# A change to a kernel

A Trainium2 kernel in Tile for eight cores. Each change is traced through the code before it is run; then its result is given, and at the end why.

## The inputs

From the reference program:

~~~python
D_MODEL = 1024
BATCH = 1
SEQ = 128
DEPTH = 2
DEC_BATCH = 1
DEC_SEQ = 512
PAST_LEN = 256
GRID_W = 64
D_FF = 2816
FOUR_GROUPS = 4
FOUR_GROUP_DIM = 64
D_FOUR = FOUR_GROUPS * FOUR_GROUP_DIM
N_HEADS = 8
QK_NOPE = 64
QK_ROPE = 32
V_DIM = 64
Q_RANK = 384
KV_RANK = 256
N_BRANCH = 2
IN_W = D_FOUR + Q_RANK + KV_RANK + QK_ROPE + N_BRANCH * D_MODEL
N_MOD = 9
ROPE_BASE = 10000.0
EPS = 1e-6
Q_BLOCK = 128
kernel_name = "hybrid_fnet_mla_macaron_step"
_drawn_inputs = setup_float32
def setup_float32(seed: int = 0) -> dict:
    key = jax.random.key(0)
    ks = iter(jax.random.split(key, 40))
    def nrm(shape, scale=1.0):
        return jax.random.normal(next(ks), shape, jnp.float32) * scale
    def gain(shape):
        return 1.0 + 0.05 * jax.random.normal(next(ks), shape, jnp.float32)
    L, D = DEPTH, D_MODEL
    return {
        "x_prompt": nrm((BATCH, SEQ, D)),
        "x_sample": nrm((DEC_BATCH, DEC_SEQ, D)),
        "cache_ckv": nrm((DEC_BATCH, DEPTH, PAST_LEN, KV_RANK)),
        "cache_krope": nrm((DEC_BATCH, DEPTH, PAST_LEN, QK_ROPE)),
        "c": nrm((DEC_BATCH, D)),
        "c_ctx": nrm((D,)),
        "w_mod": nrm((L, D, N_MOD * D), 0.5 * D ** -0.5),
        "b_mod": nrm((L, N_MOD * D), 0.01),
        "norm_ffn1": gain((L, D)),
        "w_ffn1_gate": nrm((L, D, D_FF), D ** -0.5),
        "w_ffn1_up": nrm((L, D, D_FF), D ** -0.5),
        "w_ffn1_down": nrm((L, D_FF, D), D_FF ** -0.5),
        "norm_mix": gain((L, D)),
        "w_in": nrm((L, D, IN_W), D ** -0.5),
        "w_four": nrm((L, D_FOUR, D), D_FOUR ** -0.5),
        "q_norm": gain((L, Q_RANK)),
        "w_uq": nrm((L, Q_RANK, N_HEADS * (QK_NOPE + QK_ROPE)), Q_RANK ** -0.5),
        "kv_norm": gain((L, KV_RANK)),
        "w_ukv": nrm((L, KV_RANK, N_HEADS * (QK_NOPE + V_DIM)), KV_RANK ** -0.5),
        "w_attn_proj": nrm((L, N_HEADS * V_DIM, D), (N_HEADS * V_DIM) ** -0.5),
        "w_out": nrm((L, D, D), D ** -0.5),
        "norm_ffn2": gain((L, D)),
        "w_ffn2_gate": nrm((L, D, D_FF), D ** -0.5),
        "w_ffn2_up": nrm((L, D, D_FF), D ** -0.5),
        "w_ffn2_down": nrm((L, D_FF, D), D_FF ** -0.5),
        "final_norm": gain((D,)),
    }
def setup_float32(seed=0):
    import zlib
    import numpy as np
    out = dict(_drawn_inputs(seed))
    spreads = {}
    factors = {'cache_ckv': 7.291,
     'cache_krope': 8.0,
     'b_mod': 3.78,
     'norm_ffn1': 5.409,
     'q_norm': 8.0,
     'norm_ffn2': 5.074}
    for name, (base, spread) in spreads.items():
        noise = np.random.default_rng([zlib.crc32(name.encode()), seed]).standard_normal(out[name].shape)
        drawn = base * np.exp(spread * noise) if base else spread * noise
        out[name] = __import__('jax').numpy.asarray(drawn.astype(out[name].dtype))
    for name, factor in factors.items():
        out[name] = (out[name] * factor).astype(out[name].dtype)
    return out
def setup_inputs():
    return {k: jnp.asarray(v).astype(jnp.bfloat16) for k, v in setup_float32(0).items()}
~~~

## The kernel

This version passes the check below. Parts that the changes do not touch are left out, as marked.

~~~python
import itertools
import math
import numpy as np
import ml_dtypes
import concourse.bass as bass
import concourse.tile as tile
from concourse import mybir
BF = mybir.dt.bfloat16
F32 = mybir.dt.float32
F16 = mybir.dt.float16
I32 = mybir.dt.int32
AF = mybir.ActivationFunctionType
OP = mybir.AluOpType
# ... lines 14 to 39 left out
def _tables():
# ... lines 41 to 43 left out
    bd = np.zeros((128, 256))
# ... lines 45 to 67 left out
    rope = np.zeros((128, 512))
    rope[64:96] = np.cos(ang)
    rope[96:128] = np.sin(ang)
    rk = np.stack([rope[:, r * 64:(r + 1) * 64] for r in range(8)])
    ropeq = 96.0 ** -0.5 * rope.reshape(128, 8, 4, 16).transpose(0, 2, 1, 3).reshape(128, 512)
    return (bd.astype(np.float16), tok.reshape(8 * 80, 1024).astype(np.float16), ropeq.astype(np.float16),
            rk.reshape(8 * 128, 64).astype(np.float32), np.eye(128).astype(ml_dtypes.bfloat16))
CH = [(0, 0, 32), (0, 32, 32), (1, 64, 16)]
SCALE = 96.0 ** -0.5
def kernel(tc: tile.TileContext, ins: dict, outs: list) -> None:
# ... lines 78 to 84 left out
    V, A, T, SY = nc.vector, nc.scalar, nc.tensor, nc.sync
    ET = mybir.EngineType
    with tc.sbuf_pool(name="cst", bufs=1) as cst, tc.sbuf_pool(name="wts", bufs=1) as wts, \
            tc.sbuf_pool(name="act", bufs=1) as act, tc.sbuf_pool(name="wk", bufs=1) as wk, \
            tc.psum_pool(name="ps", bufs=1) as psp, \
            tc.manual_schedule(engines={ET.PE, ET.SP, ET.DVE, ET.Activation}):
        def ps(shape, dtype=F32):
            return psp.tile(shape, dtype, name="ps", tag="ps", bufs=6)
        def psf(shape, dtype=F32):
            return psp.tile(shape, dtype, name="psf", tag="psf", bufs=2)
        wz = cst.tile([128, 512], BF, name="wz")
        nc.vector.memset(wz[:], 0.0)
        def warm(n, cols=512):
            pw = psf([128, cols])
            for _ in range(n):
                T.matmul(pw[:], wz[:, 0:128], wz[:, 0:cols], start=True, stop=True)
        def sync_dep(a, b, why):
            tc.add_manual_dep(a.ins, b.ins.name, mybir.DependencyInfo(mybir.DependencyClass.Sync, mybir.DependencyReason.DATA), reason=why)
        chain = []
        gate_on = [None]
        INFLIGHT = 800 * 1024
        def load(out, in_):
            d = SY.dma_start(out=out, in_=in_)
            if gate_on[0] is not None:
                sync_dep(d, gate_on[0], "load after a collective's source")
# ... lines 110 to 112 left out
            for e, n in reversed(chain):
                total += n
                if total > INFLIGHT:
                    sync_dep(d, e, "bounded loads in flight")
                    break
            chain.append((d, size))
            return d
        ncol = [0]
        def collect(dst, src, rearrange=None, repeat=None):
            ncol[0] += 1
            with tc.collective(replica_groups=G8, shared_outs=[dst], sems=1, stream=ncol[0] % 2) as c:
                inc = c.remote_dma_broadcast_einops(dst, src, remote_sem=c.sems[0], rearrange=rearrange, repeat=repeat)
                c.wait_inc(c.sems[0], inc, acquire=[dst])
        def drain(*gens):
            gens = list(gens)
            while gens:
                for g in list(gens):
                    if next(g, StopIteration) is StopIteration:
                        gens.remove(g)
        def adv(g, n=1):
            for _ in range(n):
                next(g, None)
        ones = cst.tile([128, 128], BF, name="ones")
        V.memset(ones[:], 1.0)
        th = cst.tile([128, 2], F32, name="th")
        A.activation(th[:], ones[:, 0:2], AF.Tanh)
        cc = cst.tile([128, 2], BF, name="cc")
        SY.dma_start(out=cc[:, 0:1], in_=ins["c"][0].rearrange("(p o) -> p o", o=1))
        SY.dma_start(out=cc[:, 1:2], in_=ins["c_ctx"].rearrange("(p o) -> p o", o=1))
        wm0 = wts.tile([128, 2048], BF, name="wm0", tag="w4")
        for h in range(2):
            SY.dma_start(out=wm0[:, h * 1024:(h + 1) * 1024], in_=ins["w_mod"][0, :, h * 1024:(h + 1) * 1024])
        pid = A.partition_id()
        ident = cst.tile([128, 128], BF, name="ident")
        A.dma_start(out=ident[:], in_=id_d[:, :])
        xow = act.tile([80, 1024], BF, name="xow", tag="src1")
        A.dma_start(out=xow[0:64, :], in_=ins["x_sample"][0, bass.ds(pid * 64, 64), :])
        A.dma_start(out=xow[64:80, :], in_=ins["x_prompt"][0, bass.ds(pid * 16, 16), :])
        brow = cst.tile([72, 2, 128], BF, name="brow")
        SY.dma_start(out=brow[:], in_=ins["b_mod"].rearrange("l (j p) -> j l p", p=128))
        grow = cst.tile([66, 128], BF, name="grow")
        SY.dma_start(out=grow[0:16, :], in_=ins["norm_ffn1"].rearrange("l (m p) -> (l m) p", p=128))
        def load_gu(l, which, piece=None):
            wg = wts.tile([128, 8, FF], BF, name="wg", tag="wg", bufs=2)
            wu = wts.tile([128, 8, FF], BF, name="wu", tag="wu", bufs=2)
            for h in range(2):
                for t, nm in ((wg, "gate"), (wu, "up")):
# ... lines 160 to 164 left out
        def load_dn(l, which):
            wd = wts.tile([128, 3, 1024], BF, name="wd", tag="wd", bufs=2)
# ... lines 167 to 171 left out
        id16 = cst.tile([128, 128], F16, name="id16")
        kS = cst.tile([97, 768], F16, name="kS")
        qS = cst.tile([97, 512], F16, name="qS")
        kP = cst.tile([97, 128], F16, name="kP")
# ... lines 176 to 182 stand in the diff
        V.memset(kS[96:97, :], -1.0)
        V.memset(kP[96:97, :], -1.0)
        V.memset(vS[:, :, 64:65], 1.0)
        V.memset(krw[:, :, 0:64], 0.0)
        A.activation(th[:], cc[:], AF.Tanh, scale=0.5)
        V.scalar_tensor_tensor(th[:], th[:], 1.0, cc[:], op0=OP.add, op1=OP.mult)
        scb = cst.tile([128, 2], F16, name="scb")
        V.tensor_scalar(scb[:], th[:], 0.5, None, OP.mult)
        mod = [cst.tile([128, 72, 2], F32, name=f"mod{l}") for l in range(L)]
        bT = cst.tile([128, 2, 72], F32, name="bT")
        gT = cst.tile([128, 66], F32, name="gT")
        def mod_part(l, wm, j0, n, tag="big_b"):
            src = act.tile([128, n * 2], F32, name="modsrc", tag="modsrc")
# ... lines 196 to 198 left out
            cp = V.tensor_copy(src[:], pm[:].rearrange("p a b -> p (a b)"))
            dst = act.tile([128, 8, n * 2], F32, name="moddst", tag=tag)
            collect(dst[:], src[:], repeat="R p f -> S p R f")
            def fin():
                V.tensor_tensor(dst[:, 0:4, :], dst[:, 0:4, :], dst[:, 4:8, :], OP.add)
                V.tensor_tensor(dst[:, 0:2, :], dst[:, 0:2, :], dst[:, 2:4, :], OP.add)
                V.tensor_tensor(dst[:, 0, :], dst[:, 0, :], dst[:, 1, :], OP.add)
                V.tensor_tensor(mod[l][:, j0:j0 + n, :], dst[:, 0, :].rearrange("p (a b) -> p a b", b=2),
                                bT[:, l, j0:j0 + n].unsqueeze(2).to_broadcast([128, n, 2]), OP.add)
            return fin, cp
        mA, mg = {}, {}
        def mk_A(l, i):
            goff = i * 16 + l * 8
            t = cst.tile([128, 8, 2], F32, name=f"mA{l}{i}")
            V.scalar_tensor_tensor(t[:], mod[l][:, (3 * i + 1) * 8:(3 * i + 2) * 8, :], 1.0,
                                   gT[:, goff:goff + 8].unsqueeze(2).to_broadcast([128, 8, 2]),
                                   op0=OP.add, op1=OP.mult)
# ... lines 216 to 218 left out
        def mk_g(l, i):
            t = cst.tile([128, 8, 2], F32, name=f"mg{l}{i}")
            V.tensor_scalar(t[:], mod[l][:, (3 * i + 2) * 8:(3 * i + 3) * 8, :], 0.5 if i == 1 else 4.0, None, OP.mult)
            mg[l, i] = t
# ... lines 223 to 227 left out
        xS = cst.tile([128, 8, 64], F32, name="xS")
        xP = cst.tile([128, 8, 16], F32, name="xP")
# ... lines 230 to 232 left out
        pt = ps([128, 8, 80], BF)
# ... lines 234 to 237 left out
        def rsqrt_g(v, shape, tag, out):
            y = wk.tile(shape, F32, name="rs_y", tag=tag + "y")
            z = wk.tile(shape, F32, name="rs_z", tag=tag + "z")
            V.tensor_scalar(y[:].bitcast(I32), v.bitcast(I32), -0.5, MAGIC, OP.mult, OP.add)
            yield
            V.tensor_tensor(z[:], y[:], y[:], OP.mult)
            yield
            V.tensor_tensor(z[:], z[:], v, OP.mult)
            yield
            V.scalar_tensor_tensor(z[:], z[:], RA, z[:], op0=OP.add, op1=OP.mult)
            yield
            V.scalar_tensor_tensor(y[:], z[:], RB, y[:], op0=OP.add, op1=OP.mult)
# ... lines 250 to 256 stand in the diff
            s, c0, n = CH[ci]
            xs = xv(ci)
            sq = wk.tile([128, 8, n], BF, name="sq", tag=f"sq{ci}")
            A.activation(sq[:], xs, AF.Square, scale=math.sqrt(ALPHA / 1024))
# ... lines 261 to 266 stand in the diff
            yield
            res = []
            yield from rsqrt_g(pv[:], [128, n], f"rn{ci}", res)
            rb = res[0][:].unsqueeze(1).to_broadcast([128, 8, n])
            if i is None:
                V.tensor_tensor(out, t[:], rb, OP.mult)
            else:
                V.tensor_tensor(t[:], t[:], rb, OP.mult)
                yield
                st["last"] = V.tensor_tensor(out, t[:], sh(l, i)[:, :, s:s + 1].to_broadcast([128, 8, n]), OP.add)
# ... lines 277 to 279 left out
        st = {}
        def gather_g(l, i, ci, rhs):
            s, c0, n = CH[ci]
# ... lines 283 to 285 left out
            def done():
                collect(hg[:].rearrange("p r m t -> p r (m t)"), hs[:].rearrange("p m t -> p (m t)"), repeat="R p f -> S p R f")
# ... lines 288 to 290 left out
        def gu_fi(w, rhs, ci, fi, a_t, hook=None):
            N = 8 * CH[ci][2]
            f0, fn = FT[fi]
            pg = ps([128, N])
            pu = ps([128, N])
            for k in range(8):
                T.matmul(pg[0:fn, :], w[0][:, k, f0:f0 + fn], rhs[ci](k), start=k == 0, stop=k == 7)
            if hook is not None:
                adv(hook)
            for k in range(8):
                T.matmul(pu[0:fn, :], w[1][:, k, f0:f0 + fn], rhs[ci](k), start=k == 0, stop=k == 7)
            tg = wk.tile([128, N], F32, name="tg", tag="tg", bufs=2)
            A.activation(tg[0:fn, :], pg[0:fn, :], AF.Tanh, scale=0.5)
            V.scalar_tensor_tensor(tg[0:fn, :], tg[0:fn, :], 1.0, pg[0:fn, :], op0=OP.add, op1=OP.mult)
            V.scalar_tensor_tensor(a_t[0:fn, fi, :], tg[0:fn, :], 1.0 / 16, pu[0:fn, :], op0=OP.mult, op1=OP.mult)
        def ffn_down(w, gate, a_t, ci):
            s, c0, n = CH[ci]
            src = act.tile([128, 8, 8, n], F16, name="src", tag=f"src{ci}")
            for m in range(8):
                pd = ps([128, 8, n])
# ... lines 311 to 317 stand in the diff
            collect(dst[:].rearrange("p r m t -> p r (m t)"), src[:].rearrange("p r m t -> p r (m t)"),
                    rearrange="R P S F -> S P R F")
            return dst
        def ffn_sum(dst, ci):
            pr = ps([128, 8, CH[ci][2]])
# ... lines 323 to 333 stand in the diff
                adv(head2)
                if fi < 2:
                    adv(prep)
                if fi == 1:
                    mid2()
            drain(head2)
            d0 = ffn_down(w, mg[l, i], a[0], 0)
            d1 = ffn_down(w, mg[l, i], a[1], 1)
            drain(prep)
            ffn_sum(d0, 0)
# ... lines 344 to 350 stand in the diff
            n1 = nxt(1)
# ... lines 352 to 361 stand in the diff
                yield from nxt(2)
            return last()
        def load_mix_a(l):
            wuq = wts.tile([128, 3, 96], BF, name="wuq", tag="wuq")
            load(wuq[:], ins["w_uq"][l].rearrange("(k p) f -> p k f", p=128))
            wkv = wts.tile([128, 2, 128], BF, name="wkv", tag="wkv")
            load(wkv[:], ins["w_ukv"][l].rearrange("(k p) f -> p k f", p=128))
            cck = wts.tile([128, 2, 256], BF, name="cck", tag="cck")
            load(cck[:], ins["cache_ckv"][0, l].rearrange("(k p) f -> p k f", p=128))
            ckr = wts.tile([128, 2, 96], BF, name="ckr", tag="ckr")
            load(ckr[:, :, 64:96], ins["cache_krope"][0, l].rearrange("(k p) f -> p k f", p=128))
            w_s = wts.tile([128, 8, 928], BF, name="w_s", tag="w_s")
# ... lines 374 to 377 left out
        def load_mix_b(l):
            w_g = wts.tile([128, 8, 2048], BF, name="w_g", tag="w_g")
# ... lines 380 to 383 left out
            w4 = wts.tile([128, 2, 1024], BF, name="w4", tag="w4")
            for k in range(2):
                load(w4[:, k, :], ins["w_four"][l][k * 128:(k + 1) * 128])
            wap = wts.tile([128, 4, 1024], BF, name="wap", tag="wap")
            for k in range(4):
                load(wap[:, k, :], ins["w_attn_proj"][l][k * 128:(k + 1) * 128])
            w_o = wts.tile([128, 8, 1024], BF, name="w_o", tag="w_o")
            for k in range(8):
                load(w_o[:, k, :], ins["w_out"][l][k * 128:(k + 1) * 128])
            return w_g, w4, wap, w_o
        def rot_cols(dst, src):
            d4 = dst.rearrange("p k (a h e) -> p k a h e", a=2, h=2)
            s4 = src.rearrange("p k (a h e) -> p k a h e", a=2, h=2)
            for a in range(2):
                V.tensor_scalar(d4[:, :, a, 0, :], s4[:, :, a, 1, :], -1.0, None, OP.mult)
# ... lines 399 to 401 left out
        def mixer_prep(l, wa):
            w_s, wuq, wkv, cck, ckr = wa
            cT = act.tile([128, 2, 256], F16, name="cT", tag="pg")
            pt = ps([128, 2, 256], BF)
# ... lines 406 to 409 left out
            pt = ps([32, 256], BF)
# ... lines 411 to 417 left out
            pv = ps([128, 2, 64])
            for kt in range(2):
                for j in range(2):
                    T.matmul(pv[:, kt, :], cT[:, j, kt * 128:(kt + 1) * 128], wkv[:, j, 64:128], start=j == 0, stop=j == 1)
            A.activation(kS[0:64, 512:768], pk[:], AF.Copy)
            A.activation(vS[:, 4:6, 0:64], pv[:], AF.Copy)
            for j in range(3):
                V.tensor_scalar(wuqg[:, j, 0:96], wuq[:, j, :], gT[:, 56 + l * 3 + j:57 + l * 3 + j], None, OP.mult)
            for j in range(2):
                V.tensor_scalar(wkvg[:, j, :], wkv[:, j, :], gT[:, 62 + l * 2 + j:63 + l * 2 + j], None, OP.mult)
# ... lines 428 to 432 left out
        def latents_g(wa, h2, c0, n, rope, store):
            w_s = wa[0]
            hv = [h2[:, k, c0:c0 + n] for k in range(8)]
            N = max(n, 52)
            hw = [h2[:, k, c0 + n - N:c0 + n] for k in range(8)]
            sq = wk.tile([128, 5, n], BF, name="sqm", tag=f"sqm{n}")
            if rope:
                pC, pA, pK, pv = ps([128, 2, n]), ps([128, 3, n]), ps([128, 1, n]), ps([128, 2, n])
                dst = [pA[:, 0, :], pA[:, 1, :], pA[:, 2, :], pC[:, 0, :], pC[:, 1, :], pK[:, 0, :]]
                pC, pA, pK = pC[:], pA[:], pK[:, 0, :]
            else:
                pL = psf([128, 8, N])
                dst = [pL[:, j, :] for j in range(6)]
                pA, pC, pK, pv = pL[:, 0:3, N - n:], pL[:, 3:5, N - n:], pL[:, 5, N - n:], pL[:, 6:8, N - n:]
            for j, c in ((3, 640), (4, 768), (0, 256), (1, 384), (2, 512)):
                for k in range(8):
                    T.matmul(dst[j], w_s[:, k, c:c + 128], hw[k], start=k == 0, stop=k == 7)
                if rope and j == 4:
                    A.activation(sq[:, 3:5, :], pC, AF.Square, scale=math.sqrt(ALPHA / 256))
                yield
            for k in range(8):
                T.matmul(dst[5], krw[:, k, :], hw[k], start=k == 0, stop=k == 7)
            if not rope:
                A.activation(sq[:, 3:5, :], pC, AF.Square, scale=math.sqrt(ALPHA / 256))
            A.activation(sq[:, 0:3, :], pA, AF.Square, scale=math.sqrt(ALPHA / 384))
            pay = act.tile([128, 6, n], F16, name="pay", tag=f"pay{n}")
            yield
            stats(pv[:, 1, :], [sq[:, 3, :], sq[:, 4, :]], n)
# ... lines 461 to 469 stand in the diff
            V.memset(pay[0:64, 5, :], 0.0)
# ... lines 471 to 477 stand in the diff
            adv(r_g, 1)
            yield
            adv(r_g, 1)
            yield
            drain(r_g)
            r = res[0]
            yield
            V.tensor_tensor(pay[:, 0:3, :], pA, r[:, 0:1, :].to_broadcast([128, 3, n]), OP.mult)
            po_ = V.tensor_tensor(pay[:, 3:5, :], pC, r[:, 1:2, :].to_broadcast([128, 2, n]), OP.mult)
            pg = act.tile([128, 8, 6, n], F16, name="pg", tag="pg" if n == 64 else "hg2")
            collect(pg[:].rearrange("p r m t -> p r (m t)"), pay[:].rearrange("p m t -> p (m t)"), repeat="R p f -> S p R f")
            store["pg"] = pg
            yield
            pF = psf([n, 256])
            for k in range(8):
                T.matmul(pF[:], hv[k], w_s[:, k, 0:256], start=k == 0, stop=k == 7)
                if k % 2 == 1 and k < 7:
# ... lines 495 to 501 stand in the diff
        def mixer(l, wa, wb, h2, head2, extra):
            w_s, wuq, wkv, cck, ckr = wa
            w_g, w4, wap, w_o = wb
            tgt = act.tile([128, 16, 80], F16, name="tgt", tag="dst0")
            def gates_g(gi, c0, n):
                N = max(n, 52)
                pgt = psf([128, 4, N])
                for j in range(4):
                    c = (gi * 4 + j) * 128
                    for k in range(8):
                        T.matmul(pgt[:, j, :], w_g[:, k, c:c + 128], h2[:, k, c0 + n - N:c0 + n], start=k == 0, stop=k == 7)
                    if j == 3:
                        A.activation(tgt[:, gi * 4:gi * 4 + 4, c0:c0 + n], pgt[:, :, N - n:], AF.Tanh, scale=0.5)
                    yield
            S, P = {}, {}
            sg = latents_g(wa, h2, 0, 64, True, S)
            adv(sg, 7)
            gs = itertools.chain(*[gates_g(gi, 0, 64) for gi in range(4)])
            adv(gs, 2)
            adv(sg, 4)
            adv(head2)
# ... lines 523 to 529 stand in the diff
            drain(head2)
            drain(gs)
            extra[0]()
            lp = latents_g(wa, h2, 64, 16, False, P)
            pg = S["pg"]
# ... lines 535 to 538 left out
            A.activation(kS[0:64, 0:512], pk[:].rearrange("p r t -> p (r t)"), AF.Copy)
            pqs = []
            for hf in range(2):
                pq = ps([128, 2, 128])
                pqs.append(pq[:].rearrange("p r t -> p (r t)"))
                for j in range(3):
# ... lines 545 to 558 stand in the diff
                    T.matmul(pvv[(r % 2) * 64:(r % 2) * 64 + 64, r // 2, :], pg[:, r, 3 + j, :], wkvg[:, j, 64:128], start=j == 0, stop=j == 1)
            A.activation(vS[:, 0:4, 0:64], pvv[:], AF.Copy)
            mx = wk.tile([128, 5, 2], F16, name="mx", tag="mx")
            mxb = wk.tile([128, 5], F16, name="mxb", tag="mxb")
            osb = act.tile([128, 4, 64], F16, name="osb")
            rl = wk.tile([128, 5], F32, name="rl", tag="rl")
            pT = {}
            def rowmax(qt):
                pa = ps([128, 512])
                T.matmul(pa[:], qS[0:96, qt * 128:(qt + 1) * 128], kS[0:96, 0:512], start=True, stop=True)
                pb = ps([128, 256])
                T.matmul(pb[:], qS[0:96, qt * 128:(qt + 1) * 128], kS[0:96, 512:768], start=True, stop=True)
                V.tensor_reduce(mx[:, qt, 0:1], pa[:], AX.X, OP.max)
                V.tensor_reduce(mx[:, qt, 1:2], pb[:], AX.X, OP.max)
                V.tensor_tensor(mxb[:, qt:qt + 1], mx[:, qt, 0:1], mx[:, qt, 1:2], OP.max)
            def maxrow(qt):
                pm = ps([1, 128])
                T.matmul(pm[:], mxb[:, qt:qt + 1], id16[:], start=True, stop=True)
                A.activation(qS[96:97, qt * 128:(qt + 1) * 128], pm[:], AF.Copy)
            def scores(qt):
                t = act.tile([128, 6, 128], F16, name="pT", tag=("hg0", "src1")[qt % 2])
                pT[qt] = t
                qv = qS[:, qt * 128:(qt + 1) * 128]
                for k0, kn in ((0, 4), (4, 2)):
# ... lines 583 to 585 left out
                    A.activation(t[:, k0:k0 + kn, :], pst[:], AF.Exp)
            def weigh(qt):
                po = ps([128, 65])
                for kt in range(6):
# ... lines 590 to 621 stand in the diff
            oownP = act.tile([16, 8, 64], F16, name="oownP")
            def prompt_g():
                pg = P["pg"]
                pq2 = ps([128, 8, 16])
# ... lines 626 to 630 left out
                A.activation(qP[0:96, :], pq2[0:96].rearrange("p r t -> p (r t)"), AF.Copy, scale=SCALE)
                A.activation(kP[0:64, :], pk2[:].rearrange("p r t -> p (r t)"), AF.Copy)
# ... lines 633 to 641 left out
                A.activation(vS[:, 6, 0:64], pvP[:], AF.Copy)
# ... lines 643 to 645 left out
                A.activation(qP[96:97, :], pm2[:], AF.Copy)
# ... lines 647 to 650 left out
                A.activation(pTP[:], pst[:], AF.Exp)
                yield
                poP = ps([128, 65])
                T.matmul(poP[:], pTP[:], vS[:, 6, :], start=True, stop=True)
                osP = act.tile([128, 64], F16, name="osP")
                V.reciprocal(rl[:, 4:5], poP[:, 64:65])
                V.tensor_scalar(osP[:], poP[:, 0:64], rl[:, 4:5], None, OP.mult)
# ... lines 658 to 701 stand in the diff
                    T.transpose(pt[:, k, :], ov[:, k * 128:(k + 1) * 128], id16[0:n, 0:n])
                oT = act.tile([128, 4, n], F16, name="oT", tag=f"oT{n}")
                V.tensor_copy(oT[:], pt[:])
                yield
                for hf in range(2):
                    pa = ps([128, 4, n])
                    for m in range(4):
                        c = (hf * 4 + m) * 128
                        for k in range(4):
                            T.matmul(pa[:, m, :], wap[:, k, c:c + 128], oT[:, k, :], start=k == 0, stop=k == 3)
                    mo = wk.tile([128, 4, n], F16, name="mo", tag=f"mo{n}")
# ... lines 713 to 719 stand in the diff
                    pw = ps([128, 4, N])
                    for m in range(4):
                        c = (hf * 4 + m) * 128
# ... lines 723 to 757 stand in the diff
                    A.activation(ckG[:, j, :], ckP[:, j, :], AF.Copy, scale=gT[:, 62 + l * 2 + j:63 + l * 2 + j])
                yield
                pt = ps([128, 3, 128], F16)
                for j in range(2):
                    T.transpose(pt[:, j, :], ckG[:, j, :], id16[:])
                T.transpose(pt[:, 2, 0:96], kP[0:96, :], id16[0:96, 0:96])
                co = act.tile([128, 288], BF, name="co")
                A.activation(co[:, 0:256], pt[:, 0:2, :].rearrange("p a b -> p (a b)"), AF.Copy)
                A.activation(co[:, 256:288], pt[:, 2, 64:96], AF.Copy)
                nc.gpsimd.dma_start(out=outs[2][0, l], in_=co[:, 0:256])
# ... lines 768 to 773 stand in the diff
                yield from out_g(1, 64, 16)
                yield from gather_g(l, 2, 2, rhs)
                yield from cache_g()
            return rhs, rest()
        def y_out(ci):
            s, c0, n = CH[ci]
            yT = act.tile([128, 8, n], BF, name="yT", tag=f"hs{ci}")
            def done():
                pt = ps([n, 8, 128], BF)
                for m in range(8):
                    T.transpose(pt[:, m, :], yT[:, m, :], ident[:])
                yo = act.tile([n, 1024], BF, name="yo", tag=f"hg{ci}")
                V.tensor_copy(yo[:, 0:512], pt[:, 0:4, :].rearrange("p a b -> p (a b)"))
                A.activation(yo[:, 512:1024], pt[:, 4:8, :].rearrange("p a b -> p (a b)"), AF.Copy)
                yg = wts.tile([n, 8, 1024], BF, name="yg", tag=["w_g", "w_s", "w_o"][ci])
                collect(yg[:], yo[:], repeat="R p f -> S p R f")
# ... lines 790 to 796 stand in the diff
        for l in range(L):
            T.transpose(pt[:, l, :], brow[:, l, :], ident[0:72, 0:72])
        V.tensor_copy(bT[:], pt[:])
        pt = ps([128, 16], BF)
# ... lines 801 to 805 left out
        sq = {}
        mfin()
        mk_A(0, 0)
        gens = [gather_g(0, 0, ci, rhs) for ci in range(3)]
# ... lines 810 to 816 stand in the diff
        gate_on[0] = st["last"]
        wm1a = wts.tile([128, 4096], BF, name="wm1a", tag="w_o")
        for h in range(4):
            load(wm1a[:, h * 1024:(h + 1) * 1024], ins["w_mod"][0, :, 2048 + h * 1024:2048 + (h + 1) * 1024])
        for r0, nm, cnt in ((16, "norm_mix", 16), (32, "norm_ffn2", 16), (56, "q_norm", 6), (62, "kv_norm", 4)):
            SY.dma_start(out=grow[r0:r0 + cnt, :], in_=ins[nm].rearrange("l (m p) -> (l m) p", p=128))
        SY.dma_start(out=grow[48:56, :], in_=ins["final_norm"].rearrange("(m p) -> m p", p=128))
        wf = (*gu, load_dn(0, 1))
        bd = cst.tile([128, 256], F16, name="bd")
        rope = cst.tile([128, 512], F16, name="rope")
        rk = cst.tile([128, 64], F32, name="rk")
        tokt = cst.tile([64, 8, 128], F16, name="tokt")
        tokp = cst.tile([16, 8, 32], F16, name="tokp")
        wa = load_mix_a(0)
        SY.dma_start(out=bd[:], in_=bd_d[:, :])
        SY.dma_start(out=rope[64:128, :], in_=rope_d[64:128, :])
        pis = SY.partition_id()
        SY.dma_start(out=rk[:], in_=rk_d[bass.ds(pis * 128, 128), :])
        SY.dma_start(out=tokt[:], in_=tok_d[bass.ds(pis * 80, 64), :].rearrange("p (r c) -> p r c", r=8))
        SY.dma_start(out=tokp[:], in_=tok_d[bass.ds(pis * 80 + 64, 16), :].rearrange("p (r c) -> p r c", r=8)[:, :, 0:32])
        wm1b = wts.tile([128, 3072], BF, name="wm1b", tag="wm1b")
# ... lines 838 to 841 left out
        drain(gens[2])
# ... lines 843 to 845 left out
        def l0_mid():
            pt = ps([128, 66], BF)
            T.transpose(pt[:], grow[:], ident[0:66, 0:66])
            V.tensor_copy(gT[:, 16:66], pt[:, 16:66])
            st["f"], _ = mod_part(0, wm1a, 16, 32)
        def l0_mid2():
            st["f"]()
# ... lines 853 to 856 left out
        last = ffn(0, 0, wf, rhs, nn, nothing, l0_mid, l0_mid2, mixer_prep(0, wa))
        def ex0():
            st["f"], _ = mod_part(0, wm1b, 48, 24)
        def ex1():
            st["f"]()
            mk_A(0, 2)
            mk_g(0, 2)
        rhs, last = mixer(0, wa, wb, h2, last, (ex0, ex1))
        gate_on[0] = st["xm"]
        gu1 = load_gu(1, 1)
        wm3 = wts.tile([128, 2048], BF, name="wm3", tag="w4")
# ... lines 868 to 870 left out
        wm2 = wts.tile([128, 7168], BF, name="wm2", tag="w_o")
# ... lines 872 to 878 left out
        last = ffn(0, 2, wf2, rhs, lambda ci: gather_g(1, 0, ci, rhs1), last, lambda: None, l1_mid2)
# ... lines 880 to 882 left out
        def m_mid():
            st["f"], _ = mod_part(1, wm2, 16, 56)
        def m_mid2():
            st["f"]()
            mk_g(1, 0)
            mk_A(1, 1)
            mk_g(1, 1)
            mk_A(1, 2)
            mk_g(1, 2)
        last = ffn(1, 0, wf, rhs1, nn, last, m_mid, m_mid2, mixer_prep(1, wa))
# ... lines 893 to 895 stand in the diff
~~~

## The check

Each version is built for the chip and then run in the instruction-level simulator with its race detector on. The run must end, and the outputs must be finite and agree with the reference within bounds. A version can fail by a data race, a semaphore race, a deadlock, NaN or inf, wrong values, a read of memory that it has not written, or a refusal by the build. The simulator fills memory that was never written with NaN and refuses most reads of bytes that still belong to an earlier tile. Tile gives a tile its slot at its first write; tiles of one tag take their slots in the order in which the code first writes them, while other ready work may be reordered; a deadlock over slots is found when the kernel is built.

## Change 1, to the kernel above

~~~diff
--- before.py
+++ after.py
@@ -176,7 +176,7 @@
         qP = cst.tile([97, 128], F16, name="qP")
         vS = cst.tile([128, 7, 65], F16, name="vS")
         krw = wts.tile([128, 8, 128], BF, name="krw")
-        epsr = cst.tile([2, 80], BF, name="epsr")
+        epsr = cst.tile([2, 128], BF, name="epsr")
         hi = float(np.float32(ml_dtypes.bfloat16(EPS * ALPHA)))
         V.memset(epsr[:], EPS * ALPHA - hi)
         V.memset(epsr[0:1, :], hi)
@@ -250,7 +250,8 @@
             out.append(y)
             yield
         def stats(pv, sqs, n):
-            T.matmul(pv, ones[0:2, :], epsr[:, 0:n], start=True, stop=False)
+            if n:
+                T.matmul(pv, ones[0:2, :], epsr[:, 0:n], start=True, stop=False)
             for m, q in enumerate(sqs):
                 T.matmul(pv, ones[:], q, start=False, stop=m == len(sqs) - 1)
         def norm_g(l, i, ci, out, done=None):
@@ -261,6 +262,7 @@
             yield
             pv = ps([128, n])
             stats(pv[:], [sq[:, m, :] for m in range(8)], n)
+            yield
             t = wk.tile([128, 8, n], F32, name="nt", tag=f"nt{ci}")
             gain = gT[:, 48:56].unsqueeze(2) if i is None else mA[l, i][:, :, s:s + 1]
             V.tensor_tensor(t[:], xs, gain.to_broadcast([128, 8, n]), OP.mult)
@@ -311,7 +313,7 @@
                 for fi, (f0, fn) in enumerate(FT):
                     T.matmul(pd[:], w[2][0:fn, fi, m * 128:(m + 1) * 128], a_t[0:fn, fi, :], start=fi == 0, stop=fi == 2)
                 if m % 2 or ci == 2:
-                    A.activation(src[:, :, m, :], pd[:], AF.Copy, scale=gate[:, m, s:s + 1])
+                    st["d2"] = A.activation(src[:, :, m, :], pd[:], AF.Copy, scale=gate[:, m, s:s + 1])
                 else:
                     V.tensor_scalar(src[:, :, m, :], pd[:], gate[:, m, s:s + 1], None, OP.mult)
             dst = act.tile([128, 8, 8, n], F16, name="dst", tag=f"dst{ci}")
@@ -323,11 +325,16 @@
             for r in range(8):
                 T.matmul(pr[:], id16[:], dst[:, r, :, :], start=r == 0, stop=r == 7)
             V.tensor_tensor(xv(ci), xv(ci), pr[:], OP.add)
+        outq = []
+        def flush():
+            while outq:
+                sync_dep(outq.pop(0)(), st["d2"], "after the last partial sums")
         def ffn(l, i, w, rhs, nxt, head2, mid, mid2, prep=iter(())):
             a = [gu_new(0), gu_new(1), gu_new(2)]
             for fi in range(3):
-                gu_fi(w, rhs, 0, fi, a[0], head2)
-                adv(head2)
+                gu_fi(w, rhs, 0, fi, a[0], head2 if fi or l == i == 1 or i == 2 else None)
+                if fi or i == 2:
+                    adv(head2)
             mid()
             for fi in range(3):
                 gu_fi(w, rhs, 1, fi, a[1], head2)
@@ -344,7 +351,7 @@
             n0 = nxt(0)
             adv(n0)
             gu_fi(w, rhs, 2, 0, a[2])
-            adv(n0, 2)
+            adv(n0, 3)
             gu_fi(w, rhs, 2, 1, a[2])
             adv(n0, 4)
             ffn_sum(d1, 1)
@@ -352,10 +359,12 @@
             adv(n1)
             drain(n0)
             gu_fi(w, rhs, 2, 2, a[2])
-            adv(n1)
+            adv(n1, 2)
             warm(1, 256)
             d2 = ffn_down(w, mg[l, i], a[2], 2)
+            flush()
             drain(n1)
+            flush()
             def last():
                 ffn_sum(d2, 2)
                 yield
@@ -461,9 +470,7 @@
             stats(pv[:, 0, :], [sq[:, j, :] for j in range(3)], n)
             if rope:
                 t1 = wk.tile([128, n], F32, name="t1", tag="t1")
-                t2 = wk.tile([128, n], F32, name="t2", tag="t2")
-                V.tensor_tensor(t1[64:96, :], pK[64:96, :], rk[64:96, :], OP.mult)
-                V.tensor_tensor(t2[64:96, :], pK[96:128, :], rk[96:128, :], OP.mult)
+                V.tensor_tensor(t1[64:128, :], pK[64:128, :], rk[64:128, :], OP.mult)
             res = []
             r_g = rsqrt_g(pv[:] if rope else pv, [128, 2, n], f"rm{n}", res)
             adv(r_g, 1)
@@ -471,7 +478,7 @@
             V.memset(pay[96:128, 5, :], 0.0)
             adv(r_g, 1)
             if rope:
-                V.tensor_tensor(pay[64:96, 5, :], t1[64:96, :], t2[64:96, :], OP.add)
+                V.tensor_tensor(pay[64:96, 5, :], t1[64:96, :], t1[96:128, :], OP.add)
             else:
                 V.tensor_copy(pay[64:96, 5, :], pK[64:96, :])
             yield
@@ -495,7 +502,7 @@
                     yield
             fp = act.tile([n, 256], F16, name="fp", tag=f"fp{n}")
             sync_dep(A.activation(fp[:], pF[:], AF.Copy), po_, "payload travels first")
-            fg = act.tile([n, 8, 256], F16, name="fg", tag="dst1" if n == 64 else "hg1")
+            fg = act.tile([n, 8, 256], F16, name="fg", tag="dst1")
             collect(fg[:], fp[:], repeat="R p f -> S p R f")
             store["fg"] = fg
             yield
@@ -523,7 +530,7 @@
             adv(gs, 2)
             adv(head2)
             drain(sg)
-            adv(head2)
+            adv(head2, 2)
             adv(gs, 2)
             adv(head2, 2)
             adv(gs, 2)
@@ -545,14 +552,10 @@
                     T.matmul(pq[:].rearrange("p q (r j) -> p q r j", j=16), wuqg[:, j, :],
                              pg[:, :, j, hf * 32:hf * 32 + 32].rearrange("p r (q j) -> p q r j", q=2), start=j == 0, stop=j == 2)
                 A.activation(qS[0:64, hf * 256:hf * 256 + 256], pqs[hf][0:64], AF.Copy, scale=SCALE)
-            def rope_q(hf):
-                c0 = hf * 256
-                u1 = wk.tile([128, 256], F16, name="u1", tag="u1")
-                u2 = wk.tile([128, 256], F16, name="u2", tag="u2")
-                V.tensor_tensor(u1[64:96, :], pqs[hf][64:96], rope[64:96, c0:c0 + 256], OP.mult)
-                V.tensor_tensor(u2[64:96, :], pqs[hf][96:128], rope[96:128, c0:c0 + 256], OP.mult)
-                V.tensor_tensor(qS[64:96, c0:c0 + 256], u1[64:96, :], u2[64:96, :], OP.add)
-            rope_q(0)
+            u1 = wk.tile([128, 2, 256], F16, name="u1", tag="u1")
+            for hf in range(2):
+                V.tensor_tensor(u1[64:128, hf, :], pqs[hf][64:128], rope[64:128, hf * 256:hf * 256 + 256], OP.mult)
+                V.tensor_tensor(qS[64:96, hf * 256:hf * 256 + 256], u1[64:96, hf, :], u1[96:128, hf, :], OP.add)
             pvv = ps([128, 4, 64])
             for r in range(8):
                 for j in range(2):
@@ -590,32 +593,65 @@
                     T.matmul(po[:], pT[qt][:, kt, :], vS[:, kt, :], start=kt == 0, stop=kt == 5)
                 V.reciprocal(rl[:, qt:qt + 1], po[:, 64:65])
                 V.tensor_scalar(osb[:, qt, :], po[:, 0:64], rl[:, qt:qt + 1], None, OP.mult)
+            fr = act.tile([128, 2, 80], F16, name="fr")
+            ma = act.tile([128, 8, 80], F16, name="ma")
+            mrg = act.tile([128, 8, 80], F16, name="mrg")
+            def four_g(u, c0, n):
+                pfr = ps([128, 2, n])
+                for j in range(2):
+                    for cs in range(2):
+                        T.matmul(pfr[:, j, :], bd[:, cs * 128:(cs + 1) * 128], u[:, j, cs * n:(cs + 1) * n], start=cs == 0, stop=cs == 1)
+                V.tensor_copy(fr[:, :, c0:c0 + n], pfr[:])
+                yield
+                pa = ps([128, 8, n])
+                for m in range(8):
+                    for k in range(2):
+                        T.matmul(pa[:, m, :], w4[:, k, m * 128:(m + 1) * 128], fr[:, k, c0:c0 + n], start=k == 0, stop=k == 1)
+                V.scalar_tensor_tensor(ma[:, :, c0:c0 + n], tgt[:, 0:8, c0:c0 + n], 1.0, pa[:], op0=OP.add, op1=OP.mult)
+                yield
+            def fourP_g():
+                pUP = ps([128, 2, 32])
+                for j in range(2):
+                    for r in range(8):
+                        T.matmul(pUP[:, j, :], P["fg"][:, r, j * 128:(j + 1) * 128], tokp[:, r, :], start=r == 0, stop=r == 7)
+                UP = act.tile([128, 2, 32], F16, name="UP")
+                A.activation(UP[:], pUP[:], AF.Copy)
+                yield
+                yield from four_g(UP, 64, 16)
+            def fourS_g():
+                pU = psf([128, 2, 128])
+                for j in range(2):
+                    for r in range(8):
+                        T.matmul(pU[:, j, :], S["fg"][:, r, j * 128:(j + 1) * 128], tokt[:, r, :], start=r == 0, stop=r == 7)
+                        if r % 4 == 3:
+                            if r == 7 and j == 1:
+                                U = act.tile([128, 2, 128], F16, name="U")
+                                A.activation(U[:], pU[:], AF.Copy)
+                            yield
+                yield from four_g(U, 0, 64)
+            fs = fourS_g()
             rowmax(0)
-            rope_q(1)
             rowmax(1)
-            adv(lp, 2)
+            adv(fs)
             maxrow(0)
-            adv(lp, 1)
+            rowmax(2)
             scores(0)
-            rowmax(2)
-            adv(lp, 1)
+            adv(fs)
             maxrow(1)
-            adv(lp, 1)
+            rowmax(3)
             scores(1)
             weigh(0)
-            rowmax(3)
-            adv(lp, 1)
             maxrow(2)
-            adv(lp, 1)
+            adv(fs)
             scores(2)
             weigh(1)
-            adv(lp, 2)
             maxrow(3)
-            adv(lp, 2)
+            adv(fs)
             scores(3)
             weigh(2)
-            adv(lp, 1)
+            adv(fs)
             weigh(3)
+            drain(fs)
             oown = act.tile([64, 8, 64], F16, name="oown")
             collect(oown[:], osb[:], rearrange="R (S j) q d -> S (q j) R d")
             ckP = act.tile([128, 2, 128], F16, name="ckP")
@@ -658,44 +694,7 @@
                 collect(oownP[:], osP[:], rearrange="R (S j) d -> S j R d")
                 yield
             pp = prompt_g()
-            fgS = S["fg"]
-            pU = ps([128, 2, 128])
-            for j in range(2):
-                for r in range(8):
-                    T.matmul(pU[:, j, :], fgS[:, r, j * 128:(j + 1) * 128], tokt[:, r, :], start=r == 0, stop=r == 7)
-            U = act.tile([128, 2, 128], F16, name="U")
-            A.activation(U[:], pU[:], AF.Copy)
-            fr = act.tile([128, 2, 80], F16, name="fr")
-            ma = act.tile([128, 8, 80], F16, name="ma")
-            mrg = act.tile([128, 8, 80], F16, name="mrg")
-            def four_g(u, c0, n):
-                pfr = ps([128, 2, n])
-                for j in range(2):
-                    for cs in range(2):
-                        T.matmul(pfr[:, j, :], bd[:, cs * 128:(cs + 1) * 128], u[:, j, cs * n:(cs + 1) * n], start=cs == 0, stop=cs == 1)
-                V.tensor_copy(fr[:, :, c0:c0 + n], pfr[:])
-                yield
-                pa = ps([128, 8, n])
-                for m in range(8):
-                    for k in range(2):
-                        T.matmul(pa[:, m, :], w4[:, k, m * 128:(m + 1) * 128], fr[:, k, c0:c0 + n], start=k == 0, stop=k == 1)
-                V.scalar_tensor_tensor(ma[:, :, c0:c0 + n], tgt[:, 0:8, c0:c0 + n], 1.0, pa[:], op0=OP.add, op1=OP.mult)
-                yield
-            def fourP_g():
-                pUP = ps([128, 2, 32])
-                for j in range(2):
-                    for r in range(8):
-                        T.matmul(pUP[:, j, :], P["fg"][:, r, j * 128:(j + 1) * 128], tokp[:, r, :], start=r == 0, stop=r == 7)
-                UP = act.tile([128, 2, 32], F16, name="UP")
-                A.activation(UP[:], pUP[:], AF.Copy)
-                yield
-                yield from four_g(UP, 64, 16)
-            fs = four_g(U, 0, 64)
-            drain(lp)
-            adv(fs)
-            warm(2, 256)
-            adv(fs)
-            extra[1]()
+            adv(lp, 6)
             def attn_out_g(ov, c0, n):
                 pt = ps([128, 4, n], F16)
                 for k in range(4):
@@ -713,7 +712,7 @@
                     V.scalar_tensor_tensor(mo[:], tgt[:, 8 + hf * 4:12 + hf * 4, c0:c0 + n], 1.0, pa[:], op0=OP.add, op1=OP.mult)
                     V.tensor_tensor(mrg[:, hf * 4:hf * 4 + 4, c0:c0 + n], mo[:], ma[:, hf * 4:hf * 4 + 4, c0:c0 + n], OP.add)
                     yield
-            def out_g(s, c0, n):
+            def out_g(s, c0, n, then=None):
                 x = xP if s else xS
                 N = max(n, 52)
                 for hf in range(2):
@@ -723,35 +722,55 @@
                         for k in range(8):
                             T.matmul(pw[:, m, :], w_o[:, k, c:c + 128], mrg[:, k, c0 + n - N:c0 + n], start=k == 0, stop=k == 7)
                     pw = pw[:, :, N - n:]
-                    tm = wk.tile([128, 4, n], F32, name="tm", tag=f"tm{n}")
-                    V.tensor_tensor(tm[:], pw, mg[l, 1][:, hf * 4:hf * 4 + 4, s:s + 1].to_broadcast([128, 4, n]), OP.mult)
-                    xs = x[:, hf * 4:hf * 4 + 4, :]
-                    st["xm"] = V.tensor_tensor(xs, xs, tm[:], OP.add)
+                    tm = wk.tile([128, 4, n], F32, name="tm", tag=f"tm{n}{hf}")
+                    for t0 in range(0, n, 32):
+                        t1 = min(n, t0 + 32)
+                        tv, xs = tm[:, :, t0:t1], x[:, hf * 4:hf * 4 + 4, t0:t1]
+                        V.tensor_tensor(tv, pw[:, :, t0:t1], mg[l, 1][:, hf * 4:hf * 4 + 4, s:s + 1].to_broadcast([128, 4, t1 - t0]), OP.mult)
+                        if hf == 1 and t0 == 0 and n == 64:
+                            st["xm"] = V.tensor_tensor(xs, xs, tv, OP.add)
+                            if then:
+                                then()
+                        else:
+                            st["xm"] = V.tensor_tensor(xs, xs, tv, OP.add)
                     yield
-            drain(attn_out_g(oown[:].rearrange("p r d -> p (r d)"), 0, 64))
-            oS = out_g(0, 0, 64)
-            drain(oS)
-            gp = itertools.chain(*[gates_g(gi, 64, 16) for gi in range(4)])
+            gp0 = itertools.chain(*[gates_g(gi, 64, 16) for gi in range(4)])
+            aS = attn_out_g(oown[:].rearrange("p r d -> p (r d)"), 0, 64)
+            adv(aS)
+            adv(lp)
+            adv(aS)
+            adv(lp, 2)
+            adv(aS)
+            extra[1]()
+            adv(lp, 3)
+            adv(gp0, 2)
+            drain(aS)
+            gp = gp0
             fp = fourP_g()
             rhs = {}
             n0 = gather_g(l, 2, 0, rhs)
             n1 = gather_g(l, 2, 1, rhs)
-            adv(n0)
+            drain(out_g(0, 0, 64, lambda: adv(n0)))
             adv(n1)
-            adv(gp, 4)
+            adv(gp, 2)
             adv(n0, 2)
-            adv(gp, 2)
+            adv(gp)
+            adv(n0, 4)
+            adv(n1)
+            adv(lp, 2)
+            drain(n0)
+            adv(n1, 3)
+            adv(lp, 2)
+            adv(n1, 2)
             adv(pp)
-            drain(n0)
-            adv(n1, 1)
+            drain(n1)
+            drain(lp)
             adv(gp, 4)
             adv(pp)
-            adv(gp, 2)
+            adv(gp, 4)
             adv(pp)
-            drain(n1)
-            adv(fp)
+            adv(gp, 3)
             adv(pp)
-            adv(gp, 4)
             def cache_g():
                 ckG = act.tile([128, 2, 128], F16, name="ckG")
                 for j in range(2):
@@ -768,6 +787,7 @@
                 nc.gpsimd.dma_start(out=outs[3][0, l], in_=co[:, 256:288])
                 yield
             def rest():
+                drain(gp)
                 yield from pp
                 yield from fp
                 yield from attn_out_g(oownP[:].rearrange("p r d -> p (r d)"), 64, 16)
@@ -790,7 +810,7 @@
                 nn = 64 if s == 0 else 16
                 o = outs[1 - s][0].rearrange("(r t) d -> t r d", t=nn)
                 t0 = c0 if s == 0 else 0
-                SY.dma_start(out=o[t0:t0 + n], in_=yg[:])
+                outq.append(lambda: SY.dma_start(out=o[t0:t0 + n], in_=yg[:]))
             return norm_g(0, None, ci, yT[:], done)
         nothing = iter(())
         pt = ps([128, 2, 72], BF)
@@ -810,7 +830,7 @@
         for g in gens:
             adv(g)
         for g in gens[:2]:
-            adv(g)
+            adv(g, 2)
         warm(8)
         drain(gens[0])
         drain(gens[1])
@@ -893,3 +913,4 @@
         rhs, last = mixer(1, wa, wb, h2, last, (lambda: None, lambda: None))
         last = ffn(1, 2, wf2, rhs, y_out, last, lambda: None, lambda: None)
         drain(last)
+        flush()
~~~

### Trace

**1.** The main hunks, in order.
- `epsr` grows from [2,80] to [2,128] BF.
- `stats` guards its first matmul with `if n`.
- `norm_g` gains one yield after `stats`.
- `ffn_down` records `st["d2"]`. `outq` and `flush` are new, and `ffn` gives head2 fewer advances in `fi == 0` when `i == 0`.
- `adv(n0, 3)`, `adv(n1, 2)` and two `flush()` calls enter `ffn`.
- `t2` goes; `t1[64:128]` takes one multiply, and the add reads `t1[64:96]` and `t1[96:128]`.
- Prompt `fg` moves from tag hg1 to dst1, and head2 gets one more advance in the mixer.
- `rope_q` becomes `u1` [128,2,256], with the same kind of add.
- `fourS_g` takes `pU` from psf and is interleaved with attention. `lp` moves after the `oown` collective.
- `out_g` splits its columns by 32, uses tags `tm{n}{hf}` and calls `then`. The gate, `lp`, `n0`, `n1`, `pp` order is rewritten, and `rest` drains `gp`.
- `y_out` queues its store; a final `flush()` ends the kernel.

**2.** `epsr`, `stats`. The two memsets, over `epsr[:]` and `epsr[0:1, :]`, cover the wider tile. The printed n are 32, 16 and 64, so `if n` is always true and the `start=True` matmul still opens each group. Nothing changes.

**3.** The new yield in `norm_g`. At startup each generator has one advance, then `adv(g, 2)` takes the first two past `stats` and past the gain multiply, where the old single advance ended. In `ffn`, `adv(n0, 3)` absorbs it and `drain` finishes both. `pv` merely stays open across one more step.

**4.** The head2 condition. `l == i == 1` never holds, since i is 0 or 2. For i=0 the first trip passes None. Could rhs[2] then be missing? `drain(head2)` stands before `ffn_down` and before every `gu_fi(w, rhs, 2, ...)`, so it is complete.

**5.** The output queue. Could the lambda take a later `yg`? `o`, `t0` and `yg` are locals of one call of `done`, and `n` belongs to one `y_out`, so each lambda keeps its own. In the last ffn, `drain(n0)` queues the first store. `st["d2"]` is then set by m=7 of `ffn_down(..., 2)`, and `flush()` comes after it. `drain(n1)` queues the second and the next flush issues it. `drain(last)` queues the third, and the final `flush()` issues it. The dependency points back at an ACT instruction already traced, so it closes no cycle, and all three stores are issued.

**6.** The rope arithmetic. t1 rows 64–95 hold pK·cos and rows 96–127 hold pK·sin, as `t1` and `t2` did. One multiply writes both halves before the add. For q, rows 64–127 of `u1[:, hf, :]` are written just before their add, for hf=0 and hf=1. Values and dtypes are unchanged.

**7.** Are those adds legal? `t1[64:96, :], t1[96:128, :]` are two SBUF inputs starting in quadrants 2 and 3; the `u1` add has the same form. The old code had both inputs at 64. The Trainium skill's VectorE page warns that such an instruction can hang with a later VectorE instruction whose second-port read shares a quadrant when no wait lies between, and that AWS's compiler back end refuses it with NCC_IBIR297. Against the hang, Tile makes the later dangerous VectorE instructions wait for it, outside `tile_critical` and staggered loops; neither is printed here. Tile thus accepts and guards the form, and the hang closes. Whether this build applies the back end's comparison no printed line decides, so a refusal remains an open risk.

**8.** Prompt `fg` in dst1. Tag dst1 passes from ffn's d1 to sample fg, then prompt fg, then the next d1. Sample fg's readers are the matmuls in `fourS_g`, complete in code at `drain(fs)`. Prompt fg is first written at the end of `lp`, after that. Its reader `fourP_g` runs in `rest`, which the next ffn drains before `ffn_down(..., 1)`. Meanwhile hg1 is free for n1, which now gathers earlier. The order is consistent.

**9.** The `lp` count. `latents_g` yields five times in the loop, 6 after `pay`, 7 after the rope branch, 8, 9, 10 after the drain, 11 after the pg collect, 12–14 inside pF at k=1, 3, 5, and 15 after fg. The new calls reach 6, 7, 9 and 12; then 14; then the end. `P["pg"]` exists from 11, and the first `adv(pp)` follows the end.

**10.** psf has two slots; can PE deadlock? During `fs` only `pU` is open, because `lp` starts after `drain(fs)`. `pL` opens at `lp`'s first advance and is last read by the pay multiplies in step 11. At 12, `pF` opens. `adv(gp0, 2)` opens gate tile 0, making two. `adv(gp, 2)` runs j=2 and j=3, whose Tanh reads tile 0. The next `adv(gp)` opens gate tile 1 while `pF` still lacks k=6 and 7.

Strict rotation would hand tile 1 the slot of `pF` and block PE. Tile, however, allocates from a free pool at first write, and tile 0's last reader precedes tile 1's first write. Tile 1 takes that slot; then `lp` finishes `pF`. No third tile is open.

**11.** Gate count: 2 + 2 + 1 + 4 + 4 + 3 = 16, exactly four groups of four. The last Tanh is issued at the sixteenth advance, so `tgt` columns 64:80 are written before `fourP_g` and the prompt `attn_out_g` read them. `tgt` holds dst0 until `drain(head2)`, after which `ffn_down(..., 0)` claims it.

**12.** `fourS_g`. Its yields fall at r=3 and r=7 for j=0 and j=1, then two in `four_g`. U is assigned at j=1, r=7, before use. Five advances plus `drain(fs)` exhaust it. `ma` is complete before `attn_out_g` adds it, and sample gates were drained earlier.

**13.** Attention order. `maxrow(q)` always follows `rowmax(q)`, `scores(q)` follows `maxrow(q)`, and `weigh(q)` follows `scores(q)`. pT tiles 2 and 3 reuse hg0 and src1 after `weigh(0)` and `weigh(1)` have read 0 and 1. `scores(2)` comes after `weigh(0)`, and `scores(3)` after `weigh(1)`.

**14.** `out_g`. For hf=0 it updates columns 0:32 and 32:64 of blocks 0–3; for hf=1, t0=0 it updates columns 0:32 of blocks 4–7, then calls `adv(n0)`. Is that Square early? It reads 32 columns of all eight blocks, each updated by then. n1 begins after `out_g` is drained. For n=16 the single trip is 0:16 and `then` is None. The last sample update sets `st["xm"]`, which gates later loads.

**15.** `extra[1]()` moved. It makes mA[0,2] and mg[0,2]. n0 first evaluates mA after its Square, beyond `drain(out_g(...))`, which comes later than `extra[1]()`. `out_g` uses mg[l,1], made before. The values exist in time.

**16.** Space. Two extra tm tiles add 1024 and 256 bytes, and the enlarged `u1` replaces `u1` plus `u2` at equal size; `t2` returns 256. Growth is about 1 KiB. The total cannot be formed.

**17.** Weighing. No race, stale read, missing value or slot cycle follows from the printed lines. The riskiest new accesses are the adds over partitions 64 and 96, closed as a hang by Tile's guard but left open as a possible refusal. Next is gate tile 1 beside the unfinished `pF`, closed by the `j == 3` Tanh that frees a slot. The forecast is a pass, with a build refusal as the main alternative.

Verdict before the run: it passes the check (chance of passing: 64 in 100).

### Result

The version passed the check.

## Why change 1 passed

A near version deadlocked:

~~~text
concourse.bass_interp.DeadlockException: Deadlock detected!
Tile wm3_1838 (needed by I-1839, InstDMACopy from kernel.py::107) is waiting for a slot of tag 'w4' of pool 'wts' (bufs=1); all of that tag's slots are held by w4_352.
Tile fg_1793 (needed by I-1794, InstRemoteDMABroadcastHostgenTriggerAnt from kernel.py::123) is waiting for a slot of tag 'hg1' of pool 'act' (bufs=1); all of that tag's slots are held by hg_1556.
If the tiles on a line above must be live at the same time, raise bufs= for their tag or give some of them another tag.
[cut]
~~~

From that version to this one (the hunks that bear on the fault; 9 others are left out):

~~~diff
--- before.py
+++ after.py
@@ -503,5 +503,5 @@
             fp = act.tile([n, 256], F16, name="fp", tag=f"fp{n}")
             sync_dep(A.activation(fp[:], pF[:], AF.Copy), po_, "payload travels first")
-            fg = act.tile([n, 8, 256], F16, name="fg", tag="dst1" if n == 64 else "hg1")
+            fg = act.tile([n, 8, 256], F16, name="fg", tag="dst1")
             collect(fg[:], fp[:], repeat="R p f -> S p R f")
             store["fg"] = fg
@@ -635,26 +633,24 @@
             rowmax(0)
             rowmax(1)
-            rope_q(1)
-            adv(fs, 1)
+            adv(fs)
             maxrow(0)
-            adv(fs, 1)
+            rowmax(2)
             scores(0)
-            rowmax(2)
+            adv(fs)
             maxrow(1)
-            adv(fs, 1)
+            rowmax(3)
             scores(1)
             weigh(0)
-            rowmax(3)
-            adv(fs, 1)
             maxrow(2)
-            adv(fs, 1)
+            adv(fs)
             scores(2)
             weigh(1)
             maxrow(3)
-            adv(lp, 1)
+            adv(fs)
             scores(3)
             weigh(2)
-            adv(fs, 1)
+            adv(fs)
             weigh(3)
+            drain(fs)
             oown = act.tile([64, 8, 64], F16, name="oown")
             collect(oown[:], osb[:], rearrange="R (S j) q d -> S (q j) R d")
@@ -742,5 +737,11 @@
             gp0 = itertools.chain(*[gates_g(gi, 64, 16) for gi in range(4)])
             aS = attn_out_g(oown[:].rearrange("p r d -> p (r d)"), 0, 64)
-            adv(aS, 3)
+            adv(aS)
+            adv(lp)
+            adv(aS)
+            adv(lp, 2)
+            adv(aS)
+            extra[1]()
+            adv(lp, 3)
             adv(gp0, 2)
             drain(aS)
@@ -752,15 +753,23 @@
             drain(out_g(0, 0, 64, lambda: adv(n0)))
             adv(n1)
-            adv(gp, 4)
+            adv(gp, 2)
             adv(n0, 2)
+            adv(gp)
+            adv(n0, 4)
+            adv(n1)
             adv(lp, 2)
-            adv(gp, 2)
             drain(n0)
+            adv(n1, 3)
             adv(lp, 2)
-            adv(n1, 1)
-            adv(gp, 4)
+            adv(n1, 2)
+            adv(pp)
             drain(n1)
             drain(lp)
             adv(gp, 4)
+            adv(pp)
+            adv(gp, 4)
+            adv(pp)
+            adv(gp, 3)
+            adv(pp)
             def cache_g():
                 ckG = act.tile([128, 2, 128], F16, name="ckG")
~~~

The easiest place to break was the prompt `fg`, a tile of a tag with one slot. The near version gave it "hg1". There `lp` had only 1 + 6 + 2 + 2 = 11 advances when `drain(n1)` ran (the 6 is `adv(lp, 6)`, which no printed hunk changes), and `fg` is collected just before yield 15. So `n1` took hg1 for its `hg`, and `drain(lp)` then asked for the same slot. The message shows this: `fg_1793` waits for 'hg1', held by `hg_1556`.

`hg` is released only after the next ffn's chunk-1 `gu_fi` matmuls. The prompt `fourP_g` matmuls, which need `fg`, come through `head2` ahead of the end of those on PE, so neither can go first. The line on `w4` is likely a consequence: the prompt `four_g` still has to read the old `w4`, and it stands behind `fg`.

This version writes `tag="dst1"`. That slot's sample `fg` has its last reader before `drain(fs)` ends, and the next `d1` comes after `drain(head2)`. It also finishes `lp` before `drain(n1)`, with 6 + 1 + 2 + 3 + 2 + 2 = 16 advances; whether that order alone would do is not run.

The rule comes from the code and the message: a tag with one slot needs the old tile's last reader to be reachable without the new tile.

On a chip. No chip run of this version is shown, and a pass in the simulator leaves that open.

The trace in hindsight. The forecast was right. Step 8 decided it: it follows dst1 through sample `fg`, prompt `fg` and the next `d1`, and says hg1 is free for `n1`.

Step 10 is false in one detail, "while `pF` still lacks k=6 and 7": `lp` stands at yield 12 there, so only k=0 and 1 are issued and k=2 to 7 are lacking. Its conclusion holds, since gate tile 0 is released by the `j == 3` Tanh.

The yield count in step 9, the 16 gate advances in step 11 and the growth in step 16 recount correctly.

The result settles step 7's doubt for this check only: the build took adds starting at partitions 64 and 96. Why that build did not apply the back end's NCC_IBIR297 comparison to them no printed line says, so that stays open.

To carry over. When generators are reordered, list for each single-slot tag the order of first writes and each tile's last reader, and check that no last reader stands on an in-order engine behind a reader of the next tile of that tag.
